# A change to a kernel

A Trainium2 kernel in raw Bass. Each change is traced through the code before it is run; then its result is given, and at the end why.

## The inputs

From the reference program:

~~~python
D_MODEL = 1024
BATCH = 1
SEQ = 256
DEPTH = 2
N_META = 16
CONV_GROUPS = 8
CONV_GROUP_DIM = 64
D_CONV = CONV_GROUPS * CONV_GROUP_DIM
CONV_WIDTH = 3
MLA_HEADS = 8
QK_NOPE = 64
QK_ROPE = 32
V_HEAD = 64
Q_LORA = 256
KV_LORA = 128
D_MLA = MLA_HEADS * V_HEAD
ROPE_BASE = 10000.0
Q_BLOCK = 128
NEG_INF = -1e30
D_FF = 2816
N_BRANCH = 2
ALPHA = (2 * DEPTH) ** 0.25
BETA = (8 * DEPTH) ** -0.25
LN_EPS = 1e-5
RMS_EPS = 1e-6
IN_SPLITS = (D_CONV, D_CONV, D_CONV, Q_LORA, KV_LORA, QK_ROPE, D_MODEL, D_MODEL)
D_IN = sum(IN_SPLITS)
CHUNK = 64
N_BRANCH_2 = 3
POOL_GROUPS = 4
POOL_GW = 128
POOL_W = POOL_GROUPS * POOL_GW
POOL_WINDOWS = (2, 4, 8, 16)
ML_HEADS = 4
ML_DH = 128
ML_W = ML_HEADS * ML_DH
CONV_W = 4
FOX_HEADS = 8
FOX_DH = 64
FOX_W = FOX_HEADS * FOX_DH
N_EXPERTS = 8
TOP_K = 2
D_FF_EXPERT = 3584
MOE_BLOCK = 128
NORM_EPS = 1e-6
IN_SIZES = (POOL_W, ML_W, ML_W, ML_W, ML_W, ML_HEADS, ML_HEADS, FOX_W, FOX_W, FOX_W, FOX_HEADS, N_BRANCH_2 * D_MODEL)
def setup_inputs(seed=0):
    out = dict(first_inputs(seed))
    for name, value in second_inputs(seed + 1).items():
        if name != "x":
            out[name + "_2"] = value
    return out
def setup_inputs(seed=0):
    import zlib
    import numpy as np
    out = dict(_drawn_inputs(seed))
    spreads = {}
    factors = {'mix_b_gate': 8.0,
     'q_norm_g': 8.0,
     'kv_norm_g': 6.786,
     'ml_b_i_2': 64.0,
     'moe_b_router_2': 3.671}
    for name, (base, spread) in spreads.items():
        noise = np.random.default_rng([zlib.crc32(name.encode()), seed]).standard_normal(out[name].shape)
        drawn = base * np.exp(spread * noise) if base else spread * noise
        out[name] = __import__('jax').numpy.asarray(drawn.astype(out[name].dtype))
    for name, factor in factors.items():
        out[name] = (out[name] * factor).astype(out[name].dtype)
    return out
~~~

## The kernel

This version passes the check below. Parts that the changes do not touch are left out, as marked.

~~~python
from contextlib import ExitStack
import numpy as np
import concourse.bass as bass
from concourse import mybir
F32 = mybir.dt.float32
F16 = mybir.dt.float16
U32 = mybir.dt.uint32
I32 = mybir.dt.int32
ALU = mybir.AluOpType
ACT = mybir.ActivationFunctionType
AX = mybir.AxisListType
P = 128
D = 1024
KC = D // P
SEQ = 256
META = 16
T1 = SEQ + META
T2 = SEQ
DEPTH = 2
FF = 2816
FC = FF // P
FFE = 3584
EC = FFE // P
EXPERTS = 8
HEADS1 = 8
NOPE, ROPE, VH = 64, 32, 64
# ... lines 27 to 29 left out
ALPHA = (2 * DEPTH) ** 0.25
LN_EPS, RMS_EPS = 1e-5, 1e-6
NEG = -1e30
WS = 64.0
UNW = 1.0 / WS
SLOTS = 4
# ... lines 36 to 45 stand in the diff
        self.first, self.units, self.size, self.base, self.after, self.gates = first, units, size, base, after, gates
def schedule(rows, first, vec, act, gates, behind):
    out = {}
    sizes = [size for _, units, size, _, _, _ in rows for _ in range(units)] + behind
    at = 0
    for name, units, size, who, outputs, up in rows:
        out[name] = Phase(first + at, units, size, vec if who == "vec" else act, sizes[at + units:at + units + 2], gates)
        at += units
        vec += outputs if who == "vec" else 0
        act += outputs if who == "act" else 0
        gates += outputs if up else 0
    return out, first + at, vec, act, gates
# ... lines 58 to 69 left out
MIX2 = [
    ("values", 4, UNIT, "act", 4, False),
    ("small", 1, KC * 16, "act", 1, False),
    ("plain", 10, UNIT, "act", 10, False),
    ("gated", 14, UNIT, "act", 14, False),
    ("group", 1, 4 * P, "act", 2, False),
    ("branch", KC, 12 * P, "vec", KC, False),
# ... lines 77 to 91 stand in the diff
LAT_SQUARED, LAT_SUMMED, LAT_ROOT, LAT_NORMED, LAT_HI, LAT_LO = 2, 3, 5, 6, 8, 9
C1 = {"ln_g": 0, "ln_b": 24, "gate_b": 48, "conv": 64, "q_g": 76, "kv_g": 78}
N1 = 79
C2 = {"mix_g": 0, "pool_s": 8, "conv": 12, "ml_g": 44, "ffn_g": 48}
# ... lines 96 to 102 left out
def over_units(eng, phase, quads, body, loop=True):
    trips = phase.units // SLOTS if loop else 0
    if trips > 1:
        with eng.Fori(0, trips) as trip:
            for j in range(SLOTS):
                body(trip, j, phase.first + j, quads + trip)
    else:
        trips = 0
    for u in range(trips * SLOTS, phase.units):
        body(u // SLOTS, u % SLOTS, phase.first + u % SLOTS, quads + u // SLOTS)
def over_units_ahead(eng, phase, quads, split, take, loop=True):
    same = phase.after == [phase.size, phase.size]
    inner = phase.units if same else max(phase.units - AHEAD, 0)
    trips = inner // SLOTS if loop else 0
    def step(trip, j, q, size, take_first=False):
        g = phase.first + j
        if take_first:
            take(trip, j, g, q)
        if size:
            split(g + AHEAD, q, size)
        if not take_first:
            take(trip, j, g, q)
    if trips > 1:
        with eng.Fori(0, trips) as trip:
            for j in range(SLOTS):
                step(trip, j, quads + trip, phase.size)
    else:
        trips = 0
    for u in range(trips * SLOTS, phase.units):
        late = u + AHEAD - phase.units
# ... lines 133 to 138 stand in the diff
    k = Core()
    def sb(name, shape, dt):
        return ctx.enter_context(nc.sbuf_tensor(name, shape, dt))
    def sem(name):
        return ctx.enter_context(nc.semaphore(name))
    k.w32 = sb("w32", [P, SLOTS, UNIT], F32)
    k.w_hi = sb("w_hi", [P, SLOTS, UNIT], F16)
    k.w_lo = sb("w_lo", [P, SLOTS, UNIT], F16)
    k.h = sb("h", [P, KC, T1], F32)
    k.x_hi = sb("x_hi", [P, KC, T1], F16)
    k.x_lo = sb("x_lo", [P, KC, T1], F16)
    k.sq = sb("sq", [P, KC, T1], F32)
    ff = sb("ff", [P, EC * T2], F32)
# ... lines 152 to 155 left out
    k.a_hi3 = ff[:, 0:EC * P // 2].bitcast(F16).rearrange("p (c t) -> p c t", t=P)
    k.a_lo3 = ff[:, EC * P // 2:EC * P].bitcast(F16).rearrange("p (c t) -> p c t", t=P)
# ... lines 158 to 161 left out
    k.qkc = ff[:, 0:8 * T2].rearrange("p (c t) -> p c t", t=T2)
    k.vtok = ff[:, 8 * T2:16 * T2].rearrange("p (t n) -> p t n", n=4 * T2)
    k.tap = ff[:, 16 * T2:24 * T2].rearrange("p (c t) -> p c t", t=T2)
    mix = sb("mix", [P, 48 * T2], F32)
    k.mix1 = mix[:, 0:32 * T1].rearrange("p (c t) -> p c t", t=T1)
    k.vt1 = mix[:, 32 * T1:32 * T1 + 3 * 512].rearrange("p (b n) -> p b n", n=512)
    k.mix2 = mix[:, :].rearrange("p (c t) -> p c t", t=T2)
    k.tokens = mix[:, 0:3 * D].rearrange("p (b n) -> p b n", n=D)
# ... lines 170 to 190 stand in the diff
    k.pr = ff[:, at:at + BUFS * T1].rearrange("p (b t) -> p b t", t=T1)
    at += BUFS * T1
    k.pt = ff[:, at:at + 2 * 432].rearrange("p (b t) -> p b t", t=432)
# ... lines 194 to 213 left out
    k.gates = sb("gates", [P, 2, EXPERTS], F32)
    k.member = sb("member", [P, 2, EXPERTS], F32)
    k.sel = sb("sel", [P, 2, EXPERTS], F32)
    k.slot_gate = sb("slot_gate", [P, EXPERTS], F32)
    k.gate_now = sb("gate_now", [P, 1], F32)
# ... lines 219 to 221 left out
    k.slot_col = sb("slot_col", [P, 1], F32)
    k.ms = sb("ms", [P, 2, 4], F32)
    k.rows = sb("rows", [N1, P], F32)
    k.col = sb("col", [P, N1], F32)
# ... lines 226 to 238 left out
    k.icnt = sb("icnt", [P, 4, 16], F32)
    k.eidx = sb("eidx", [P, EXPERTS], F32)
    k.eps = sb("eps", [P, 3], F32)
# ... lines 242 to 247 stand in the diff
    k.unit_done = sem("unit_done")
    k.vec_evac = sem("vec_evac")
    k.act_evac = sem("act_evac")
    k.silu_ready = sem("silu_ready")
    k.ff_ready = sem("ff_ready")
# ... lines 253 to 283 left out
    k.scored = sem("scored")
# ... lines 285 to 293 left out
    k.merged_ready = sem("merged_ready")
# ... lines 295 to 319 left out
    k.choice_ready = sem("choice_ready")
    k.more_ready = sem("more_ready")
    k.slots_ready = sem("slots_ready")
    k.hi_gathered = sem("hi_gathered")
    k.lo_gathered = sem("lo_gathered")
    k.xe_hi_ready = sem("xe_hi_ready")
# ... lines 326 to 331 stand in the diff
    k.row_ready = sem("row_ready")
    k.lg_ready = sem("lg_ready")
    k.lg_exped = sem("lg_exped")
# ... lines 335 to 340 left out
    k.sp_steps = sem("sp_steps")
    k.pool_steps = sem("pool_steps")
# ... lines 343 to 346 left out
def sp_program(sp, k, i, out):
    def slot(g, q, shape_a, src_a, shape_b=None, src_b=None):
        s = g % SLOTS
        sp.wait_ge(k.parts_ready, q * SLOTS + (g + 1))
        sp.sem_inc(k.sp_steps, 1)
        lo = 0
        for (c, n), src in ((shape_a, src_a), (shape_b, src_b)):
            dst = k.w32[:, s, lo:lo + c * n].rearrange("p (c n) -> p c n", n=n)
            sp.dma_start(dst, src).then_inc(k.loaded[s], 16)
            lo += c * n
    def chunks(w, c0, c, n0, n):
        return w[c0 * P:(c0 + c) * P, :][:, bass.ds(n0, n)].rearrange("(c p) n -> p c n", p=P)
    def up(phase, q, w_gate, w_up, gate0, up0):
        def unit(trip, j, g, q):
            u = (trip * SLOTS + j) * P
            slot(g, q, (KC, P), chunks(w_gate, 0, KC, u + gate0, P), (KC, P), chunks(w_up, 0, KC, u + up0, P))
        over_units(sp, phase, q, unit)
    def down(phase, q, w, fc):
        half, part = fc // 2, fc // 4
        cut = [(0, part), (part, half - part)]
        def unit(trip, j, g, q):
            m = (trip * 2 + j // 2) * P
            at = (j % 2) * half
            (a0, an), (b0, bn) = cut
            slot(g, q, (an, P), chunks(w, at + a0, an, m, P), (bn, P), chunks(w, at + b0, bn, m, P))
        over_units(sp, phase, q, unit)
    def wide(phase, q, w, col):
        def unit(trip, j, g, q):
            c = col(trip, j)
            slot(g, q, (KC // 2, 256), chunks(w, 0, KC // 2, c, 256), (KC // 2, 256), chunks(w, KC // 2, KC // 2, c, 256))
# ... lines 377 to 386 left out
        for at, u in enumerate(WIN_ORDER):
# ... lines 388 to 403 left out
    for l in range(DEPTH):
# ... lines 405 to 415 left out
        def branch2(trip, j, g, q):
            m = (trip * SLOTS + j) * P
            slot(g, q, (4, P), chunks(i["w_br_pool_2"][l], 0, 4, m, P), (4, P), chunks(i["w_br_ml_2"][l], 0, 4, m, P))
            dst = k.w32[:, g % SLOTS, 8 * P:12 * P].rearrange("p (c n) -> p c n", n=P)
            sp.dma_start(dst, chunks(i["w_br_fox_2"][l], 0, 4, m, P)).then_inc(k.fox_loaded[g % SLOTS], 16)
        over_units(sp, s["branch"], 0, branch2)
        wide(s["wout"], 0, i["w_out_2"][l], lambda t, j: (t * SLOTS + j) * 256)
# ... lines 423 to 439 stand in the diff
    with sp.If(more > 0):
        moe_round(1)
def act_program(act, k, i, out):
    def split(g, q, size):
        s = g % SLOTS
        act.wait_ge(k.loaded[s], (q + g // SLOTS) * 32 + 32)
        if size == 12 * P:
            layer = 0 if g < S21["values"].first else 1
            first = (S20, S21)[layer]["branch"].first
            act.wait_ge(k.fox_loaded[s], (q + (g - first) // SLOTS + 2 * layer) * 16 + 16)
        act.wait_ge(k.unit_done, q * SLOTS + (g + 1))
        act.activation(k.w_hi[:, s, 0:size], k.w32[:, s, 0:size], ACT.Copy, scale=WS).then_inc(k.hi_ready, 1)
    def unit_used(g, q):
        act.wait_ge(k.unit_done, q * SLOTS + (g + 1 + SLOTS))
    def up(phase, q, vec0, gates0, t, loop=True):
        def take(trip, j, g, q):
            o = trip * SLOTS + j
            unit_used(g, q)
            act.wait_ge(k.vec_evac, vec0 + o + (phase.base + 1))
            act.activation(k.silu[:, j % 2, 0:t], k.ps[:, 2 * (j % 2), 0:t], ACT.Silu, scale=UNW).then_inc(k.silu_ready, 1)
        over_units_ahead(act, phase, q, split, take, loop)
# ... lines 461 to 464 left out
    def layer_norm(n, b0):
# ... lines 466 to 471 left out
        for c in range(KC):
            act.wait_ge(k.ln_scaled, n * KC + (c + 1))
            act.activation(k.x_hi[:, c, :], k.sq[:, c, :], ACT.Identity, bias=k.col[:, b0 + c:b0 + c + 1]).then_inc(k.x_hi_ready, 1)
# ... lines 475 to 537 left out
        for name, src, n in (("ln_g", i["ln_g"][l].rearrange("i (c p) -> (i c) p", p=P), 24),
                             ("ln_b", i["ln_b"][l].rearrange("i (c p) -> (i c) p", p=P), 24),
                             ("gate_b", i["mix_b_gate"][l].rearrange("i (c p) -> (i c) p", p=P), 16),
                             ("conv", i["conv_w"][l].rearrange("i (c p) -> (i c) p", p=P), 12),
                             ("q_g", i["q_norm_g"][l].rearrange("(c p) -> c p", p=P), 2),
                             ("kv_g", i["kv_norm_g"][l].rearrange("(c p) -> c p", p=P), 1)):
# ... lines 544 to 612 left out
    for l in range(DEPTH):
# ... lines 614 to 641 left out
        def take_gated(trip, j, g, q):
# ... lines 643 to 645 left out
            act.activation(k.mix2[:, bass.ds(c, 2), :], k.ps[:, b:b + 2, 0:T2], ACT.Sigmoid, scale=UNW).then_inc(k.act_evac, 1)
        over_units_ahead(act, s["gated"], 0, split, take_gated)
        act.wait_ge(k.taps_ready, l + 1)
        act.activation(k.qkc[:, :, :], k.qkc[:, :, :], ACT.Silu).then_inc(k.qk_ready, 1)
        g = s["group"].first
        split(g + AHEAD, 0, s["group"].after[1])
        act.wait_ge(k.unit_done, g + 1 + SLOTS)
# ... lines 653 to 663 left out
        act.activation(k.sq[:, 4:8, 0:T2], halves(k.ps[:, 6:8, :]), ACT.Sqrt, bias=k.eps[:, 1:2], scale=float(D) / P).then_inc(k.ml_std, 1)
        def ml_high(n):
            if n == ML_HI:
                act.wait_ge(k.ml_ready, l + 1)
                act.activation(k.y_hi[:, 1, :, 0:T2], k.sq[:, 0:4, 0:T2], ACT.Copy).then_inc(k.ml_hi, 1)
        heads(i0 + 8, h0 + ML_HEADS, QB2, FOX_HEADS, softmax_exp, 0, softmax_norm, DEPTH * 24 + l * 2 * FOX_HEADS, behind=ml_high)
        for c in range(4):
            act.wait_ge(k.heads_summed, h0 + ML_HEADS + 4 * (c // 2) + 4)
            act.activation(k.y_hi[:, 2, c, 0:T2], k.ps[:, 2 + c // 2, (c % 2) * T2:(c % 2 + 1) * T2], ACT.Copy).then_inc(k.y_hi_ready, 1)
        ahead_only(s["branch"], 0)
        ahead_only(s["wout"], 0)
        act.wait_ge(k.vec_evac, s["wout"].base + 4 + 2)
        rms_norm(2 * l + 1, to_parts=l == 0)
        if l == 0:
# ... lines 678 to 717 stand in the diff
    for b in range(2):
        act.activation(k.squares[:, b, :], y[:, b, :], ACT.Square, accum_out=k.ms[:, b, 0:1])
    act.drain()
    act.activation(k.ms[:, :, 1], k.ms[:, :, 0], ACT.Sqrt, bias=k.eps[:, 1:2], scale=1.0 / D).then_inc(k.final_std, 1)
    for b in range(2):
        act.wait_ge(k.row_ready, b + 1)
        act.dma_start(out[0, b * P:(b + 1) * P, :], k.out_rows[:, b, :]).then_inc(k.stored, 16)
    act.wait_ge(k.stored, 32)
def vec_program(vec, k, i, out):
    def split(g, q, size):
        s = g % SLOTS
        vec.wait_ge(k.hi_ready, q * SLOTS + (g + 1))
        vec.scalar_tensor_tensor(k.w_lo[:, s, 0:size], k.w32[:, s, 0:size], WS, k.w_hi[:, s, 0:size],
                                 ALU.mult, ALU.subtract).then_inc(k.parts_ready, 1)
    def unit_used(g, q):
        vec.wait_ge(k.unit_done, q * SLOTS + (g + 1 + SLOTS))
    def ahead_only(phase, q):
        over_units_ahead(vec, phase, q, split, lambda trip, j, g, q: None)
    def up(phase, q, gates0, t, factor):
        def take(trip, j, g, q):
            o, b = trip * SLOTS + j, j % 2
            vec.wait_ge(k.silu_ready, gates0 + o + (phase.gates + 1))
            vec.wait_ge(k.ff_ready, gates0 + o + (phase.gates + 1))
            vec.scalar_tensor_tensor(k.prod[:, b, 0:t], k.silu[:, b, 0:t], factor * UNW, k.ps[:, 2 * b + 1, 0:t],
                                     ALU.mult, ALU.mult).then_inc(k.vec_evac, 1)
        over_units_ahead(vec, phase, q, split, take)
    def down(phase, q, add):
        def take(trip, j, g, q):
            if (j % 2) == 1:
                unit_used(g, q)
                add(trip * 2 + j // 2, k.ps[:, 2 * (j // 2), :])
        over_units_ahead(vec, phase, q, split, take)
    def add_scaled(m, acc):
        vec.scalar_tensor_tensor(k.h[:, bass.ds(m, 1), :], k.h[:, bass.ds(m, 1), :], WS * ALPHA, acc[:, 0:T1].unsqueeze(1),
                                 ALU.mult, ALU.add).then_inc(k.vec_evac, 1)
# ... lines 753 to 909 left out
    for l in range(DEPTH):
# ... lines 911 to 954 left out
        def ml_outputs(n):
# ... lines 956 to 960 left out
            if n == ML_SCALED:
# ... lines 962 to 966 left out
                vec.tensor_tensor(k.sq[:, 0:4, 0:T2], k.sq[:, 0:4, 0:T2], k.mix2[:, 20:24, :], ALU.mult).then_inc(k.ml_ready, 1)
            if n == ML_LO:
                vec.wait_ge(k.ml_hi, l + 1)
                vec.tensor_tensor(k.y_lo[:, 1, :, 0:T2], k.sq[:, 0:4, 0:T2], k.y_hi[:, 1, :, 0:T2], ALU.subtract).then_inc(k.ml_parts, 1)
        heads(i0 + 2 * ML_HEADS, QB2, FOX_HEADS, fox_mask, softmax_norm, behind=ml_outputs)
        vec.wait_ge(k.act_evac, s["group"].base + 2 + 2)
# ... lines 973 to 975 left out
        for c in range(4):
            vec.wait_ge(k.y_hi_ready, (DEPTH + l) * 4 + 2 * (c // 2) + 2)
            a = vec.tensor_tensor(k.y_lo[:, 2, c, 0:T2], k.ps[:, 2 + c // 2, (c % 2) * T2:(c % 2 + 1) * T2], k.y_hi[:, 2, c, 0:T2], ALU.subtract)
        a.then_inc(k.y_ready, 1)
        def take_branch2(trip, j, g, q):
# ... lines 981 to 985 left out
            a.then_inc(k.vec_evac, 1)
# ... lines 987 to 993 left out
            vec.tensor_tensor(k.x_lo[:, bass.ds(m, 1), 0:T2], k.prod[:, 1:2, 0:T2], k.x_hi[:, bass.ds(m, 1), 0:T2], ALU.subtract).then_inc(k.merged_ready, 1)
        over_units_ahead(vec, s["branch"], 0, split, take_branch2)
        def take_wout(trip, j, g, q):
            c, b = (trip * SLOTS + j) * 2, 2 * (j % 2)
            unit_used(g, q)
            x = k.h[:, bass.ds(c, 2), META:T1]
            vec.scalar_tensor_tensor(x, k.ps[:, b:b + 2, 0:T2], UNW, x, ALU.mult, ALU.add).then_inc(k.vec_evac, 1)
# ... lines 1001 to 1011 stand in the diff
    vec.drain()
    for b in range(2):
        vec.max(k.top[:, b, :], k.lg[:, b, :])
# ... lines 1015 to 1017 left out
    vec.tensor_tensor(k.rt[:, :, 0], k.top[:, :, 1], k.top[:, :, 0], ALU.subtract).then_inc(k.lg_ready, 1)
# ... lines 1019 to 1025 left out
    vec.tensor_tensor(k.member[:, :, :], k.ga[:, :, :], k.gb[:, :, :], ALU.add).then_inc(k.member_ready, 1)
# ... lines 1027 to 1039 left out
    vec.tensor_tensor(k.sel[:, :, :], k.member[:, :, :], k.ps[:, 5, 0:2 * EXPERTS].rearrange("p (b e) -> p b e", e=EXPERTS), ALU.mult).then_inc(k.sel_ready, 1)
    def dispatch(r):
        first = SPREAD[r]
        spread = halves(k.ps[:, first:first + 4, :])
        vec.drain()
        for b in range(2):
            for e in range(EXPERTS):
                vec.tensor_scalar(k.to_slot[:, b, e, :], k.slots[:, :], float(P * r), k.sel[:, b, e:e + 1], ALU.add, ALU.is_equal)
        if r == 0:
            vec.wait_ge(k.xt_hi_ready, 1)
            vec.tensor_tensor(k.xt_lo[:, :, :], k.ps[:, 0:4, :].rearrange("p (b c) n -> p b (c n)", b=2), k.xt_hi[:, :, :], ALU.subtract).then_inc(k.xt_ready, 1)
# ... lines 1051 to 1094 stand in the diff
    vec.reciprocal(k.ms[:, :, 2], k.ms[:, :, 1])
    vec.drain()
    y = k.ps[:, 4:8, :].rearrange("p (b c) n -> p b (c n)", b=2)
    for b in range(2):
        vec.scalar_tensor_tensor(k.out_rows[:, b, :], y[:, b, :], k.ms[:, b, 2:3], k.final_g, ALU.mult, ALU.mult).then_inc(k.row_ready, 1)
def pool_program(pool, k, i, out):
    def up(phase, vec0, t, a_hi, a_lo):
        def take(trip, j, g, q):
            o, b = trip * SLOTS + j, j % 2
            pool.wait_ge(k.vec_evac, vec0 + o + (phase.base + 2 + 1))
            pool.sem_inc(k.pool_steps, 1)
            pool.tensor_copy(a_hi[:, bass.ds(o, 1), :], k.prod[:, b:b + 1, 0:t])
            pool.drain()
            pool.tensor_tensor(a_lo[:, bass.ds(o, 1), :], k.prod[:, b:b + 1, 0:t], a_hi[:, bass.ds(o, 1), :], ALU.subtract).then_inc(k.ff_ready, 1)
        over_units(pool, phase, 0, take)
    n_const = 0
    for dst, src in ((k.tri, "c_tri"), (k.ntri, "c_ntri"), (k.mask, "c_mask"), (k.rot, "c_rot")):
        pool.dma_start(dst[:, :], i[src]).then_inc(k.const_loaded, 16)
        n_const += 1
    for dst, src in ((k.cos[64:96, :], i["c_cos"]), (k.sin[64:96, :], i["c_sin"]), (k.place[:, :, :], i["c_place"]),
# ... lines 1115 to 1120 left out
        pool.dma_start(dst, src).then_inc(k.const_loaded, 16)
        n_const += 1
    for name, c0, n in (("ml_b_i_2", 0, 4), ("ml_b_f_2", 4, 4), ("fox_b_f_2", 8, 8)):
        pool.dma_start(k.gbias[:, :, c0:c0 + n], i[name].rearrange("(a l) n -> a l n", a=1).broadcast_to([P, DEPTH, n])).then_inc(k.const_loaded, 16)
        n_const += 1
    assert n_const == N_CONST
    for name, n in (("mix_g", 8), ("pool_s", 4), ("ml_g", 4), ("ffn_g", 8)):
        src = {"mix_g": "mix_norm_g_2", "pool_s": "pool_scale_2", "ml_g": "ml_norm_g_2", "ffn_g": "ffn_norm_g_2"}[name]
        pool.dma_start(k.rows2[C2[name]:C2[name] + n, :, :], i[src].rearrange("l (c p) -> c l p", p=P)).then_inc(k.rows2_loaded, 16)
# ... lines 1130 to 1154 left out
    for l in range(DEPTH):
        s = S20 if l == 0 else S21
        pool.wait_ge(k.act_evac, s["plain"].base + 10 + 2)
# ... lines 1158 to 1180 left out
        for n in range(4):
            src = (k.pb, k.pa)[n % 2]
# ... lines 1183 to 1185 left out
        for n in range(4):
            src = (k.pb, k.pa)[n % 2]
            pool.tensor_tensor(src[:, n, z:z + T2], src[:, n, z:z + T2], k.mix2[:, n, :], ALU.subtract)
        pool.drain()
        for n in range(4):
            src = (k.pb, k.pa)[n % 2]
            pool.tensor_copy(k.y_hi[:, 2, n, 0:T2], src[:, n, z:z + T2])
        pool.drain()
        for n in range(4):
            src = (k.pb, k.pa)[n % 2]
            a = pool.tensor_tensor(k.y_lo[:, 2, n, 0:T2], src[:, n, z:z + T2], k.y_hi[:, 2, n, 0:T2], ALU.subtract)
# ... lines 1197 to 1205 stand in the diff
    with pool.If(more > 0):
        moe_round(1)
def pe_program(pe, k, i, out):
    def parts(acc, w_hi, w_lo, x_hi, x_lo, first, last):
        pe.matmul(acc, w_hi, x_hi, start=first, stop=False)
        pe.matmul(acc, w_hi, x_lo, start=False, stop=False)
        return pe.matmul(acc, w_lo, x_hi, start=False, stop=last)
    def chain(acc, s, tiles, x_hi, x_lo, first=True, last=True, ready=None):
        for n, (c, m, kc) in enumerate(tiles):
            if ready is not None:
                pe.wait_ge(k.x_ready, ready + (kc + 1))
# ... lines 1217 to 1219 left out
    def stand_alone():
        pe.sem_inc(k.pe_steps, 1)
    def weights(g, q):
        pe.wait_ge(k.parts_ready, q * SLOTS + (g + 1 + SLOTS))
    def all_out(vec, act):
        pe.wait_ge(k.vec_evac, vec)
        pe.wait_ge(k.act_evac, act)
    def up(phase, q, vec0, x_hi, x_lo, t, ready=None):
        def unit(trip, j, g, q):
            s, b = g % SLOTS, 2 * (j % 2)
            weights(g, q)
            pe.wait_ge(k.vec_evac, vec0 + (trip * SLOTS + j) + (phase.base + 1))
            for n in range(2):
                a = chain(k.ps[:, b + n, 0:t], s, [(n * D + kc * P, P, kc) for kc in range(KC)], x_hi, x_lo,
                          ready=ready if n == 0 and j == 0 else None)
            a.then_inc(k.unit_done, 1)
        over_units(pe, phase, q, unit)
    def down(phase, q, vec0, gates, a_hi, a_lo, t, fc):
        half = fc // 2
        def unit(trip, j, g, q):
            second = j % 2
            weights(g, q)
            pe.wait_ge(k.ff_ready, gates + (2 + (1 + second) * half))
            if not second:
                pe.wait_ge(k.vec_evac, vec0 + (trip * 2 + j // 2) + (phase.base + 1))
            chain(k.ps[:, 2 * (j // 2), 0:t], g % SLOTS, [(c * P, P, second * half + c) for c in range(half)], a_hi, a_lo,
                  first=not second, last=bool(second)).then_inc(k.unit_done, 1)
        over_units(pe, phase, q, unit)
    def wide(phase, q, evac, evac0, x_hi, x_lo, t, ready=None, behind=None):
        def unit(trip, j, g, q):
            s, b = g % SLOTS, 2 * (j % 2)
            weights(g, q)
            pe.wait_ge(evac, evac0 + (trip * SLOTS + j) + (phase.base + 1))
            for n in range(2):
                a = chain(k.ps[:, b + n, 0:t], s, [(kc * 256 + n * P, P, kc) for kc in range(KC)], x_hi, x_lo,
                          ready=ready if n == 0 and j == 0 and (behind is None or trip == 0) else None)
            a.then_inc(k.unit_done, 1)
            if behind is not None:
                behind(trip * SLOTS + j)
        over_units(pe, phase, q, unit, loop=behind is None)
# ... lines 1260 to 1311 left out
        for b, (at, n) in enumerate(((0, META), (META, P), (META + P, P))):
            a = pe.transpose(k.ps[:, 4 + c % 4, at:at + n], k.tokens[0:n, b, c * P:(c + 1) * P], k.ident[0:n, 0:n])
        a.then_inc(k.turned, 1)
    with pe.Fori(0, DEPTH) as l:
# ... lines 1316 to 1335 left out
        x_hi, x_lo = k.y_hi[:, 2], k.y_lo[:, 2]
# ... lines 1337 to 1372 left out
        for b, (first, n, _) in enumerate(QB1):
            acc_free(o)
            acc, t = k.ps[0:n, 2 * (o % 2), :], slice(first, first + n)
# ... lines 1376 to 1409 left out
    x_hi, x_lo = k.x_hi[:, :, 0:T2], k.x_lo[:, :, 0:T2]
    for l in range(DEPTH):
# ... lines 1412 to 1466 left out
        def fox_score(h, j, b, first, queries, keys):
            if (h, j) == (1, 0):
                pe.wait_ge(k.ml_std, l + 1)
            acc = k.ps[:, 4 + b, 0:keys]
# ... lines 1471 to 1488 left out
        def branch2(trip, j, g, q):
# ... lines 1490 to 1495 left out
            a.then_inc(k.unit_done, 1)
        over_units(pe, s["branch"], 0, branch2)
        pe.wait_ge(k.merged_ready, (DEPTH + l) * KC + KC)
# ... lines 1499 to 1503 left out
    for c in range(KC):
        pe.wait_ge(k.rms_scaled, (2 * DEPTH - 1) * KC + c + 1)
# ... lines 1506 to 1529 left out
                              x[:, t, e:e + 1].broadcast_to([P, P]), k.ident[:, :], start=True, stop=True)
        return a
    y = k.ps[:, 4:8, :].rearrange("p b n -> p (b n)")
# ... lines 1533 to 1578 stand in the diff
        gather(k.xt_lo, 0).then_inc(k.lo_gathered, 1)
    def moe_round(r):
        spread_columns(k.sel, SPREAD[r]).then_inc(k.sel_spread, 1)
# ... lines 1582 to 1584 left out
        pe.wait_ge(k.choice_ready, r + 1)
        spread_columns(k.gates, SPREAD[r]).then_inc(k.gate_spread, 1)
        pe.wait_ge(k.slots_ready, r + 1)
        if r == 0:
            start_experts_sum()
# ... lines 1590 to 1597 stand in the diff
    with pe.If(more > 0):
        moe_round(1)
    for b in range(4):
        a = pe.matmul(k.ps[:, 4 + b, :], k.zeros[:, 0:P], k.zeros, start=False, stop=True)
    a.then_inc(k.all_added, 1)
def build(nc, i, out):
    with ExitStack() as ctx:
        k = allocate(nc, ctx)
        block = ctx.enter_context(nc.Block())
        @block.sync
        def _(sp):
            sp_program(sp, k, i, out)
        @block.scalar
        def _(act):
            act_program(act, k, i, out)
        @block.vector
        def _(vec):
            vec_program(vec, k, i, out)
        @block.gpsimd
        def _(pool):
            pool_program(pool, k, i, out)
        @block.tensor
        def _(pe):
            pe_program(pe, k, i, out)
def constants():
# ... lines 1623 to 1625 left out
    half = ROPE // 2
# ... lines 1627 to 1659 left out
~~~

## The check

Each version is built for the chip and then run in the instruction-level simulator with its race detector on. The run must end, and the outputs must be finite and agree with the reference within bounds. A version can fail by a data race, a semaphore race, a deadlock, NaN or inf, wrong values, a read of memory that it has not written, or a refusal by the build. The simulator fills memory that was never written with NaN and refuses most reads of bytes that still belong to an earlier tile.

## Change 1, to the kernel above

~~~diff
--- before.py
+++ after.py
@@ -36,10 +36,17 @@
 AHEAD = 2
 BUFS = 3
 UNIT = 16 * P
-DOWN_COLS = 256
-DOWN_BLOCKS = D // DOWN_COLS
-DOWN_GROUPS = 4
-HI_GATHERED, HI_TAKEN, LO_GATHERED, LO_TAKEN = (0, 3), (1, 0), (1, 3), (2, 0)
+E_SLOTS = 6
+E_AHEAD = 3
+BLOCK = 512
+BLOCKS = FFE // BLOCK
+BLOCK_CHUNKS = BLOCK // P
+UP_UNITS = 4 * BLOCKS
+DOWN_UNITS = EC // 2
+E_UNITS = UP_UNITS + DOWN_UNITS
+assert E_UNITS % E_SLOTS == 0
+HI_GATHERED, HI_TAKEN, LO_GATHERED, LO_TAKEN = UP_UNITS + 2, UP_UNITS + 3, UP_UNITS + 6, UP_UNITS + 7
+SUM_ADDED = 1
 SPREAD = (4, 0)
 class Phase:
     def __init__(self, first, units, size, base, after, gates):
@@ -77,15 +84,11 @@
     ("wout", 4, UNIT, "vec", 4, False),
 ]
 DENSE2 = [("up", FC, UNIT, "vec", FC, True), ("down", 2 * KC, FC // 2 * P, "vec", KC, False)]
-EXPERT2 = [("up", EC, UNIT, "vec", EC, True), ("down", DOWN_BLOCKS * DOWN_GROUPS, EC // DOWN_GROUPS * DOWN_COLS, "vec", 0, False)]
 S1, L_UNITS, L_VEC, L_ACT, L_GATES = schedule(ROWS1, 0, 0, 0, 0, [UNIT, UNIT])
 S20, g_, v_, a_, s_ = schedule(MIX2 + DENSE2, DEPTH * L_UNITS, DEPTH * L_VEC, DEPTH * L_ACT, DEPTH * L_GATES, [UNIT, UNIT])
 V_LAYER1 = v_
-S21, E_FIRST, E_VEC, E_ACT, E_GATES = schedule(MIX2, g_, v_, a_, s_, [UNIT, UNIT])
-SE, g_, _, _, _ = schedule(EXPERT2, E_FIRST, E_VEC, E_ACT, E_GATES, [UNIT, UNIT])
-E_UNITS = g_ - E_FIRST
-SE_LAST, _, _, _, _ = schedule(EXPERT2, E_FIRST, E_VEC, E_ACT, E_GATES, [0, 0])
-assert L_UNITS % SLOTS == 0 and E_UNITS % SLOTS == 0
+S21, E_FIRST, E_VEC, E_ACT, E_GATES = schedule(MIX2, g_, v_, a_, s_, [0, 0])
+assert L_UNITS % SLOTS == 0
 V_END0 = S21["branch"].base
 A_PER2 = 4 + 1 + 10 + 14 + 2
 WIN_ORDER = [6, 7, 0, 1, 2, 3, 4, 5, 8, 9, 10, 11, 12, 13, 14, 15]
@@ -133,6 +136,11 @@
         step(u // SLOTS, u % SLOTS, quads + u // SLOTS, phase.size if late < 0 else phase.after[late], take_first=late == AHEAD - 1)
 def halves(banks):
     return banks.rearrange("p b (h t) -> p (b h) t", t=T2)
+def expert_units(split, take, last):
+    for u in range(E_UNITS):
+        if u + E_AHEAD < E_UNITS or not last:
+            split(u + E_AHEAD)
+        take(u)
 class Core:
     pass
 def allocate(nc, ctx):
@@ -170,21 +178,37 @@
     k.xt_hi = mix[:, 0:D].bitcast(F16).rearrange("p (b n) -> p b n", n=D)
     k.xt_lo = mix[:, D:2 * D].bitcast(F16).rearrange("p (b n) -> p b n", n=D)
     k.to_slot = mix[:, 2 * D:3 * D].bitcast(F16).rearrange("p (b e s) -> p b e s", b=2, s=P)
-    k.to_token = mix[:, 3 * D:4 * D].bitcast(F16).rearrange("p (e t) -> p e t", t=T2)
-    k.d_hi = mix[:, 4 * D:4 * D + DOWN_COLS // 2].bitcast(F16)
-    k.d_lo = mix[:, 4 * D + DOWN_COLS // 2:4 * D + DOWN_COLS].bitcast(F16)
-    at = 4 * D + DOWN_COLS
+    at = 3 * D + (EXPERTS + 1) * T2 // 2
+    k.to_token = mix[:, 3 * D:at].bitcast(F16).rearrange("p (e t) -> p e t", t=T2)
+    k.d_hi = mix[:, at:at + D // 2].bitcast(F16)
+    k.d_lo = mix[:, at + D // 2:at + D].bitcast(F16)
+    at += D
     k.final_g = mix[:, at:at + D]
-    k.out_rows = mix[:, at + D:at + 3 * D].rearrange("p (b n) -> p b n", n=D)
-    k.squares = mix[:, at + 3 * D:at + 5 * D].rearrange("p (b n) -> p b n", n=D)
-    k.zeros = mix[:, at + 5 * D:at + 5 * D + 256].bitcast(F16)
+    k.zeros = mix[:, at + D:at + D + 256].bitcast(F16)
+    at += D + 256
+    more32 = [mix[:, at + j * UNIT:at + (j + 1) * UNIT] for j in range(2)]
+    at += 2 * UNIT
+    free = EC * P
+    more16 = [ff[:, free + j * UNIT // 2:free + (j + 1) * UNIT // 2].bitcast(F16) for j in range(3)]
+    more16.append(mix[:, at:at + UNIT // 2].bitcast(F16))
+    assert free + 3 * UNIT // 2 <= EC * T2 and at + UNIT // 2 <= 48 * T2
+    k.e_w32 = [k.w32[:, j, :] for j in range(SLOTS)] + more32
+    k.e_hi = [k.w_hi[:, j, :] for j in range(SLOTS)] + more16[0:2]
+    k.e_lo = [k.w_lo[:, j, :] for j in range(SLOTS)] + more16[2:4]
+    k.out_rows = k.w32[:, 0, :].rearrange("p (b n) -> p b n", n=D)
+    k.squares = k.w32[:, 1, :].rearrange("p (b n) -> p b n", n=D)
     k.prod = sb("prod", [P, 2, T1], F32)
     k.tmp = sb("tmp", [P, 3, T1], F32)
     k.silu = k.tmp[:, 0:2, :]
     k.y_hi = sb("y_hi", [P, 3, 4, T1], F16)
     k.y_lo = sb("y_lo", [P, 3, 4, T1], F16)
-    k.pa = sb("pa", [P, 4, T1 + 2], F32)
-    k.pb = sb("pb", [P, 4, T1 + 2], F32)
+    pa = sb("pa", [P, 4 * (T1 + 2)], F32)
+    pb = sb("pb", [P, 4 * (T1 + 2)], F32)
+    k.pa = pa[:, :].rearrange("p (c t) -> p c t", t=T1 + 2)
+    k.pb = pb[:, :].rearrange("p (c t) -> p c t", t=T1 + 2)
+    k.e_silu = pa[:, 0:2 * BLOCK].rearrange("p (b n) -> p b n", n=BLOCK)
+    k.e_prod = pb[:, 0:2 * BLOCK].rearrange("p (b n) -> p b n", n=BLOCK)
+    k.scratch = k.y_hi[:, :, :, :].rearrange("p a c t -> p (a c t)")[:, 0:EXPERTS * T2].rearrange("p (e t) -> p e t", t=T2)
     at = 2 * n
     k.sc = ff[:, at:at + BUFS * T1].rearrange("p (b t) -> p b t", t=T1)
     at += BUFS * T1
@@ -242,6 +266,7 @@
     k.warm = sb("warm", [P, 1], F32)
     k.ps = ctx.enter_context(nc.psum_tensor("ps", [P, 8, 512], F32))
     k.loaded = [sem(f"loaded{j}") for j in range(SLOTS)]
+    k.e_loaded = [sem(f"e_loaded{j}") for j in range(E_SLOTS)]
     k.fox_loaded = [sem(f"fox_loaded{j}") for j in range(SLOTS)]
     k.hi_ready = sem("hi_ready")
     k.parts_ready = sem("parts_ready")
@@ -326,6 +351,7 @@
     k.xe_ready = sem("xe_ready")
     k.down_hi_ready = sem("down_hi_ready")
     k.down_ready = sem("down_ready")
+    k.sum_added_to = sem("sum_added_to")
     k.all_added = sem("all_added")
     k.final_g_loaded = sem("final_g_loaded")
     k.final_std = sem("final_std")
@@ -423,17 +449,22 @@
         if l == 0:
             up(s["up"], 0, i["ff_w_gate_2"][0], i["ff_w_up_2"][0], 0, 0)
             down(s["down"], 0, i["ff_w_down_2"][0], FC)
+    def expert_slot(u, q, c, n, src):
+        s = u % E_SLOTS
+        sp.wait_ge(k.parts_ready, q * E_UNITS + (E_FIRST + SLOTS + u + 1 - E_SLOTS))
+        sp.sem_inc(k.sp_steps, 1)
+        sp.dma_start(k.e_w32[s].rearrange("p (c n) -> p c n", n=n), src).then_inc(k.e_loaded[s], 16)
     def moe_round(r):
         with sp.Fori(0, EXPERTS) as e:
-            q = (e + r * EXPERTS) * (E_UNITS // SLOTS)
-            up(SE["up"], q, i["moe_w_gate_2"][0][e], i["moe_w_up_2"][0][e], 0, 0)
-            w = i["moe_w_down_2"][0][e]
-            n = EC // DOWN_GROUPS
-            def unit(trip, j, g, q):
-                c, col = n * j, trip * DOWN_COLS
-                slot(g, q, (n // 2, DOWN_COLS), chunks(w, c, n // 2, col, DOWN_COLS),
-                     (n - n // 2, DOWN_COLS), chunks(w, c + n // 2, n - n // 2, col, DOWN_COLS))
-            over_units(sp, SE["down"], q, unit)
+            q = e + r * EXPERTS
+            for u in range(UP_UNITS):
+                w = (i["moe_w_gate_2"], i["moe_w_up_2"])[u // 2 % 2][0][e]
+                half = KC // 2
+                expert_slot(u, q, half, BLOCK, chunks(w, u % 2 * half, half, u // 4 * BLOCK, BLOCK))
+            for d in range(DOWN_UNITS):
+                expert_slot(UP_UNITS + d, q, 2, D, chunks(i["moe_w_down_2"][0][e], 2 * d, 2, 0, D))
+    sp.wait_ge(k.parts_ready, E_FIRST + SLOTS)
+    sp.wait_ge(k.merged_ready, 2 * DEPTH * KC)
     moe_round(0)
     sp.wait_ge(k.more_ready, 1)
     more = sp.value_load(k.more[0:1, 0:1], min_val=0, max_val=1)
@@ -678,40 +709,52 @@
             up(s["up"], 0, 0, s["up"].gates, T2)
             ahead_only(s["down"], 0)
     act.dma_start(k.final_g, i["final_norm_g_2"].rearrange("(a n) -> a n", a=1).broadcast_to([P, D])).then_inc(k.final_g_loaded, 16)
+    def expert_split(u, q):
+        s = u % E_SLOTS
+        act.wait_ge(k.e_loaded[s], q * (16 * E_UNITS // E_SLOTS) + (16 * (u // E_SLOTS) + 16))
+        act.wait_ge(k.unit_done, q * E_UNITS + (E_FIRST + SLOTS + u + 1 - E_SLOTS))
+        act.activation(k.e_hi[s], k.e_w32[s], ACT.Copy, scale=WS).then_inc(k.hi_ready, 1)
     act.activation(k.warm[:, :], k.eps[:, 0:1], ACT.Exp)
+    act.wait_ge(k.unit_done, E_FIRST + SLOTS)
+    for u in range(E_AHEAD):
+        expert_split(u, 0)
     act.wait_ge(k.lg_ready, 1)
     act.activation(k.rt[:, :, 1], k.rt[:, :, 0], ACT.Exp).then_inc(k.lg_exped, 1)
     act.wait_ge(k.xt_turned, 1)
     act.activation(k.xt_hi[:, :, :], k.ps[:, 0:4, :].rearrange("p (b c) n -> p b (c n)", b=2), ACT.Copy).then_inc(k.xt_hi_ready, 1)
     def take_gathered(n):
         act.wait_ge(k.hi_gathered, n + 1)
-        act.activation(k.x_hi[:, :, 0:P], k.ps[:, 2:4, :].rearrange("p b (c s) -> p (b c) s", s=P), ACT.Copy).then_inc(k.xe_hi_ready, 1)
-    def expert(r, e, sched, last):
-        n = e + r * EXPERTS
-        q = n * (E_UNITS // SLOTS)
-        up(sched["up"], q, n * EC, None, P, loop=False)
-        act.activation(k.gate_now[:, :], k.slot_gate[:, bass.ds(e, 1)], ACT.Copy)
-        act.drain()
-        def take_block(trip, j, g, q):
-            if (trip, j) == HI_TAKEN and not last:
-                take_gathered(n + 1)
-            if j == DOWN_GROUPS - 1:
-                unit_used(g, q)
-                act.activation(k.d_hi, k.ps[:, trip % 2, 0:DOWN_COLS], ACT.Copy, scale=k.gate_now[:, 0:1]).then_inc(k.down_hi_ready, 1)
-        over_units_ahead(act, sched["down"], q, split, take_block, loop=False)
+        act.activation(k.x_hi[:, :, 0:P], k.ps[:, 0:2, :].rearrange("p b (c s) -> p (b c) s", s=P), ACT.Copy).then_inc(k.xe_hi_ready, 1)
+    def expert(r, e, last):
+        q = e + r * EXPERTS
+        def take(u):
+            b = u // 4 % 2
+            if u < UP_UNITS and u % 4 == 1:
+                act.wait_ge(k.unit_done, q * E_UNITS + (E_FIRST + SLOTS + u + 1))
+                act.wait_ge(k.vec_evac, q * BLOCKS + (E_VEC + 2 + u // 4 - 1))
+                act.activation(k.e_silu[:, b, :], k.ps[:, 2 * b, :], ACT.Silu, scale=UNW).then_inc(k.silu_ready, 1)
+            if u == UP_UNITS:
+                act.activation(k.gate_now[:, :], k.slot_gate[:, bass.ds(e, 1)], ACT.Copy)
+            if u == HI_TAKEN and not last:
+                take_gathered(q + 1)
+            if u == E_UNITS - 1:
+                act.wait_ge(k.unit_done, q * E_UNITS + (E_FIRST + SLOTS + E_UNITS))
+                act.wait_ge(k.sum_added_to, e + (r * (EXPERTS + 1) + 1))
+                act.activation(k.d_hi, k.ps[:, 2:4, :].rearrange("p b n -> p (b n)"), ACT.Copy, scale=k.gate_now[:, 0:1]).then_inc(k.down_hi_ready, 1)
+        expert_units(lambda u: expert_split(u, q), take, last)
     def moe_round(r):
+        if r:
+            for u in range(E_AHEAD):
+                expert_split(u, r * EXPERTS)
         take_gathered(r * EXPERTS)
         act.wait_ge(k.slots_ready, r + 1)
         with act.Fori(0, EXPERTS - 1) as e:
-            expert(r, e, SE, last=False)
-        expert(r, EXPERTS - 1, SE_LAST, last=True)
+            expert(r, e, last=False)
+        expert(r, EXPERTS - 1, last=True)
     moe_round(0)
     act.wait_ge(k.more_ready, 1)
     more = act.value_load(k.more[0:1, 0:1], min_val=0, max_val=1)
     with act.If(more > 0):
-        q1 = EXPERTS * (E_UNITS // SLOTS)
-        split(E_FIRST, q1, UNIT)
-        split(E_FIRST + 1, q1, UNIT)
         moe_round(1)
     act.wait_ge(k.all_added, 1)
     y = k.ps[:, 4:8, :].rearrange("p (b c) n -> p b (c n)", b=2)
@@ -1001,11 +1044,19 @@
         over_units_ahead(vec, s["wout"], 0, split, take_wout)
         vec.drain()
         if l == 1:
+            vec.memset(k.to_token[:, 0, :], 0.0)
+            vec.memset(k.d_hi, 0.0)
+            vec.memset(k.d_lo, 0.0).then_inc(k.down_ready, 1)
             vec.memset(k.zeros, 0.0).then_inc(k.zeros_set, 1)
         rms_norm(2 * l + 1, l, C2["ffn_g"], to_parts=l == 0)
         if l == 0:
             up(s["up"], 0, 0, T2, 1.0)
             down(s["down"], 0, add_plain)
+    def expert_split(u, q):
+        s = u % E_SLOTS
+        vec.wait_ge(k.hi_ready, q * E_UNITS + (E_FIRST + u + 1))
+        vec.scalar_tensor_tensor(k.e_lo[s], k.e_w32[s], WS, k.e_hi[s], ALU.mult, ALU.subtract).then_inc(k.parts_ready, 1)
+    expert_split(0, 0)
     vec.wait_ge(k.routed, 1)
     vec.tensor_tensor(k.lg[:, :, :], k.ps[:, 6:8, 0:EXPERTS],
                       k.rb[:, :].unsqueeze(1).broadcast_to([P, 2, EXPERTS]), ALU.add)
@@ -1051,44 +1102,55 @@
         vec.wait_ge(k.sel_spread, r + 1)
         if r == 0:
             vec.tensor_reduce(k.most[:, :], spread, AX.XY, ALU.max)
-        vec.tensor_scalar(k.to_token[:, :, :], spread, -float(P * r), k.slot_col[:, 0:1], ALU.add, ALU.is_equal).then_inc(k.choice_ready, 1)
+        vec.tensor_scalar(k.to_token[:, 1:1 + EXPERTS, :], spread, -float(P * r), k.slot_col[:, 0:1], ALU.add, ALU.is_equal).then_inc(k.choice_ready, 1)
         if r == 0:
             vec.drain()
             vec.tensor_scalar(k.more[:, :], k.most[:, :], float(P), None, ALU.is_gt).then_inc(k.more_ready, 1)
             take_gathered(r * EXPERTS)
+            expert_split(1, 0)
         vec.wait_ge(k.gate_spread, r + 1)
         for e in range(EXPERTS):
-            a = vec.scalar_tensor_tensor(k.squares[:, 0, e * P:e * P + T2 // 2].bitcast(F16), k.to_token[:, e, :], UNW, spread[:, e, :],
+            a = vec.scalar_tensor_tensor(k.scratch[:, e, :], k.to_token[:, 1 + e, :], UNW, spread[:, e, :],
                                          ALU.mult, ALU.mult, accum_out=k.slot_gate[:, e:e + 1])
         a.then_inc(k.slots_ready, 1)
         if r == 1:
             take_gathered(r * EXPERTS)
     def take_gathered(n):
         vec.wait_ge(k.lo_gathered, n + 1)
-        vec.tensor_copy(k.x_lo[:, :, 0:P], k.ps[:, 2:4, :].rearrange("p b (c s) -> p (b c) s", s=P)).then_inc(k.xe_ready, 1)
-    def expert(r, e, sched, last):
-        n = e + r * EXPERTS
-        q = n * (E_UNITS // SLOTS)
-        up(sched["up"], q, n * EC, P, 1.0)
-        def take_block(trip, j, g, q):
-            if (trip, j) == LO_TAKEN and not last:
-                take_gathered(n + 1)
-            if j == DOWN_GROUPS - 1:
-                vec.wait_ge(k.down_hi_ready, n * DOWN_BLOCKS + trip + 1)
-                vec.scalar_tensor_tensor(k.d_lo, k.ps[:, trip % 2, 0:DOWN_COLS], k.slot_gate[:, bass.ds(e, 1)], k.d_hi,
+        vec.tensor_copy(k.x_lo[:, :, 0:P], k.ps[:, 0:2, :].rearrange("p b (c s) -> p (b c) s", s=P)).then_inc(k.xe_ready, 1)
+    def expert(r, e, last):
+        q = e + r * EXPERTS
+        def take(u):
+            b = u // 4 % 2
+            if u < UP_UNITS and u % 4 == 3:
+                vec.wait_ge(k.unit_done, q * E_UNITS + (E_FIRST + SLOTS + u + 1))
+                vec.wait_ge(k.silu_ready, q * BLOCKS + (E_GATES + u // 4 + 1))
+                vec.wait_ge(k.ff_ready, q * BLOCKS + (E_GATES + u // 4 + 1))
+                vec.scalar_tensor_tensor(k.e_prod[:, b, :], k.e_silu[:, b, :], UNW, k.ps[:, 2 * b + 1, :],
+                                         ALU.mult, ALU.mult).then_inc(k.vec_evac, 1)
+            if u == LO_TAKEN and not last:
+                take_gathered(q + 1)
+            if u == E_UNITS - 1:
+                vec.wait_ge(k.down_hi_ready, q + 1)
+                vec.scalar_tensor_tensor(k.d_lo, k.ps[:, 2:4, :].rearrange("p b n -> p (b n)"), k.slot_gate[:, bass.ds(e, 1)], k.d_hi,
                                          ALU.mult, ALU.subtract).then_inc(k.down_ready, 1)
-        over_units_ahead(vec, sched["down"], q, split, take_block, loop=False)
+        expert_units(lambda u: expert_split(u, q), take, last)
     def moe_round(r):
+        if r:
+            vec.wait_ge(k.sum_added_to, r * (EXPERTS + 1))
+            vec.memset(k.d_hi, 0.0)
+            vec.memset(k.d_lo, 0.0).then_inc(k.down_ready, 1)
+            for u in range(E_AHEAD):
+                expert_split(u, r * EXPERTS)
         dispatch(r)
+        if not r:
+            expert_split(E_AHEAD - 1, 0)
         with vec.Fori(0, EXPERTS - 1) as e:
-            expert(r, e, SE, last=False)
-        expert(r, EXPERTS - 1, SE_LAST, last=True)
+            expert(r, e, last=False)
+        expert(r, EXPERTS - 1, last=True)
     moe_round(0)
     more = vec.value_load(k.more[0:1, 0:1], min_val=0, max_val=1)
     with vec.If(more > 0):
-        q1 = EXPERTS * (E_UNITS // SLOTS)
-        split(E_FIRST, q1, UNIT)
-        split(E_FIRST + 1, q1, UNIT)
         moe_round(1)
     vec.wait_ge(k.final_g_loaded, 16)
     vec.wait_ge(k.final_std, 1)
@@ -1197,9 +1259,18 @@
         a.then_inc(k.pool_ready, 1)
         if l == 0:
             up(s["up"], 0, T2, k.a_hi2, k.a_lo2)
+    def expert(q):
+        for block in range(BLOCKS):
+            b, rows = block % 2, slice(block * BLOCK_CHUNKS, (block + 1) * BLOCK_CHUNKS)
+            prod = k.e_prod[:, b, :].rearrange("p (c s) -> p c s", s=P)
+            pool.wait_ge(k.vec_evac, q * BLOCKS + (E_VEC + 2 + block + 1))
+            pool.sem_inc(k.pool_steps, 1)
+            pool.tensor_copy(k.a_hi3[:, rows, :], prod)
+            pool.drain()
+            pool.tensor_tensor(k.a_lo3[:, rows, :], prod, k.a_hi3[:, rows, :], ALU.subtract).then_inc(k.ff_ready, 1)
     def moe_round(r):
         with pool.Fori(0, EXPERTS) as e:
-            up(SE["up"], (e + r * EXPERTS) * EC, P, k.a_hi3, k.a_lo3)
+            expert(e + r * EXPERTS)
     moe_round(0)
     pool.wait_ge(k.more_ready, 1)
     more = pool.value_load(k.more[0:1, 0:1], min_val=0, max_val=1)
@@ -1533,46 +1604,66 @@
     def gather(x, e):
         for c in range(KC):
             for t in range(2):
-                a = pe.matmul(k.ps[:, 2 + c // 4, (c % 4) * P:(c % 4 + 1) * P], x[:, t, c * P:(c + 1) * P],
+                a = pe.matmul(k.ps[:, c // 4, (c % 4) * P:(c % 4 + 1) * P], x[:, t, c * P:(c + 1) * P],
                               k.to_slot[:, t, bass.ds(e, 1), :], start=t == 0, stop=t == 1)
         return a
-    def expert(r, e, sched, last):
-        n = e + r * EXPERTS
-        q = n * (E_UNITS // SLOTS)
-        pe.wait_ge(k.xe_ready, n + 1)
+    def add_expert(added, e):
+        pe.wait_ge(k.down_ready, added)
         stand_alone()
-        up(sched["up"], q, n * EC, k.x_hi[:, :, 0:P], k.x_lo[:, :, 0:P], P)
-        chunks = EC // DOWN_GROUPS
-        def unit(trip, j, g, q):
-            s = g % SLOTS
-            weights(g, q)
-            if trip == 0:
-                pe.wait_ge(k.ff_ready, n * EC + (sched["up"].gates + 2 + (j + 1) * chunks))
-            if trip < 2 and j == 0:
-                pe.wait_ge(k.vec_evac, n * EC + (sched["down"].base + 1))
-            acc = k.ps[:, trip % 2, 0:DOWN_COLS]
-            for c in range(chunks):
-                ff, w = j * chunks + c, slice(c * DOWN_COLS, (c + 1) * DOWN_COLS)
-                pe.matmul(acc, k.a_hi3[:, ff, :], k.w_hi[:, s, w], start=ff == 0, stop=False)
-                pe.matmul(acc, k.a_lo3[:, ff, :], k.w_hi[:, s, w], start=False, stop=False)
-                a = pe.matmul(acc, k.a_hi3[:, ff, :], k.w_lo[:, s, w], start=False, stop=ff == EC - 1)
+        for t in range(2):
+            for x in (k.d_hi, k.d_lo):
+                for n in range(2):
+                    a = pe.matmul(y[:, t * D + n * BLOCK:t * D + (n + 1) * BLOCK],
+                                  k.to_token[:, bass.ds(e, 1), t * P:(t + 1) * P].rearrange("p a t -> p (a t)"),
+                                  x[:, n * BLOCK:(n + 1) * BLOCK], start=False, stop=False)
+        a.then_inc(k.sum_added_to, 1)
+    def expert(r, e, last):
+        q = e + r * EXPERTS
+        added = e + (r * (EXPERTS + 1) + 1)
+        half = KC // 2
+        pe.wait_ge(k.xe_ready, q + 1)
+        stand_alone()
+        def expert_weights(u):
+            pe.wait_ge(k.parts_ready, q * E_UNITS + (E_FIRST + SLOTS + u + 1))
+        for u in range(UP_UNITS):
+            s, block, second = u % E_SLOTS, u // 4, u % 2
+            bank = 2 * (block % 2) + u // 2 % 2
+            expert_weights(u)
+            if block >= 2 and u % 4 == 0:
+                pe.wait_ge(k.vec_evac, q * BLOCKS + (E_VEC + 2 + block - 1))
+            for c in range(BLOCK_CHUNKS):
+                for kc in range(half):
+                    w = slice(kc * BLOCK + c * P, kc * BLOCK + (c + 1) * P)
+                    a = parts(k.ps[:, bank, c * P:(c + 1) * P], k.e_hi[s][:, w], k.e_lo[s][:, w],
+                              k.x_hi[:, second * half + kc, 0:P], k.x_lo[:, second * half + kc, 0:P],
+                              second == 0 and c == 0 and kc == 0, second == 1 and c == BLOCK_CHUNKS - 1 and kc == half - 1)
             a.then_inc(k.unit_done, 1)
-            if trip and j == 0:
-                add_block(trip - 1)
-            if (trip, j) == HI_GATHERED and not last:
+            if u == SUM_ADDED:
+                add_expert(added, e)
+        for d in range(DOWN_UNITS):
+            u = UP_UNITS + d
+            s = u % E_SLOTS
+            expert_weights(u)
+            if d == 0:
+                pe.wait_ge(k.vec_evac, q * BLOCKS + (E_VEC + 2 + BLOCKS - 1))
+            if 2 * d % BLOCK_CHUNKS == 0:
+                pe.wait_ge(k.ff_ready, q * BLOCKS + (E_GATES + 2 + d // 2 + 1))
+            for c in range(2):
+                ff = 2 * d + c
+                for n in range(2):
+                    acc, w = k.ps[:, 2 + n, :], slice(c * D + n * BLOCK, c * D + (n + 1) * BLOCK)
+                    pe.matmul(acc, k.a_hi3[:, ff, :], k.e_hi[s][:, w], start=ff == 0, stop=False)
+                    pe.matmul(acc, k.a_lo3[:, ff, :], k.e_hi[s][:, w], start=False, stop=False)
+                    a = pe.matmul(acc, k.a_hi3[:, ff, :], k.e_lo[s][:, w], start=False, stop=ff == EC - 1)
+            a.then_inc(k.unit_done, 1)
+            if u == HI_GATHERED and not last:
+                pe.wait_ge(k.vec_evac, q * BLOCKS + (E_VEC + 2 + BLOCKS))
+                stand_alone()
                 gather(k.xt_hi, e + 1).then_inc(k.hi_gathered, 1)
-            if (trip, j) == LO_GATHERED and not last:
-                pe.wait_ge(k.xe_hi_ready, n + 2)
+            if u == LO_GATHERED and not last:
+                pe.wait_ge(k.xe_hi_ready, q + 2)
                 stand_alone()
                 gather(k.xt_lo, e + 1).then_inc(k.lo_gathered, 1)
-        def add_block(block):
-            pe.wait_ge(k.down_ready, n * DOWN_BLOCKS + block + 1)
-            for t in range(2):
-                for x in (k.d_hi, k.d_lo):
-                    pe.matmul(y[:, block * DOWN_COLS + t * D:(block + 1) * DOWN_COLS + t * D],
-                              k.to_token[:, bass.ds(e, 1), t * P:(t + 1) * P].rearrange("p a t -> p (a t)"), x, start=False, stop=False)
-        over_units(pe, sched["down"], q, unit, loop=False)
-        add_block(DOWN_BLOCKS - 1)
     def gather_first(r):
         gather(k.xt_hi, 0).then_inc(k.hi_gathered, 1)
         pe.wait_ge(k.xe_hi_ready, r * EXPERTS + 1)
@@ -1590,8 +1681,9 @@
         else:
             gather_first(r)
         with pe.Fori(0, EXPERTS - 1) as e:
-            expert(r, e, SE, last=False)
-        expert(r, EXPERTS - 1, SE_LAST, last=True)
+            expert(r, e, last=False)
+        expert(r, EXPERTS - 1, last=True)
+        add_expert(r * (EXPERTS + 1) + EXPERTS + 1, EXPERTS)
     moe_round(0)
     pe.wait_ge(k.more_ready, 1)
     more = pe.value_load(k.more[0:1, 0:1], min_val=0, max_val=1)
~~~

### Trace

1. Hunks in order.
   - Constants: 6 weight slots, 3 ahead, BLOCK 512, BLOCKS 7, UP_UNITS 28, DOWN_UNITS 14, E_UNITS 42. HI at 30/31, LO at 34/35.
   - Schedule: EXPERT2 goes; S21 ends with `[0, 0]`.
   - Allocation: to_token gets 9 entries; d_hi/d_lo are D wide. Slots 4 and 5 lie in mix and ff. out_rows/squares move into w32, e_silu/e_prod into pa/pb, scratch into y_hi.
   - Semaphores: e_loaded[6], sum_added_to.
   - SP: expert_slot. ACT and vector: expert_split, expert.
   - Vector: memsets of to_token[0], d_hi and d_lo.
   - Pool: 512-column blocks.
   - PE: gather to banks 0-1, up in 0-3, down in 2-3, add_expert one expert late into 4-7.

2. Spaces, in fp32 columns. mix has 48*256 = 12288.
   - to_token 3072:4224, d_hi to 4736, d_lo to 5248, final_g to 6272, zeros to 6528.
   - more32 to 8576 and 10624, more16[3] to 11648. This fits.
   - ff has 7168: a_hi3/a_lo3 take 3584, three halves end at 6656.
   - pa is 4*274 = 1096 against 1024 needed. y_hi has 3264 fp16 against 2048. w32[:, 0, :] is 2048 = 2*D. No view overlaps a live one.

3. Can SP's DMA into e_w32[4] (mix 6528:8576) hit live layer gates? SP first waits `k.merged_ready, 2 * DEPTH * KC` = 32. PE's own wait for l=1 is (2+1)*8+8 = 32, the last merge. The merge body is partly left out, but merged_ready is on its final x_lo write. `parts_ready, E_FIRST + SLOTS` means every earlier split is done, so w32 slots 0-3 are free despite the change from modulo 4 to modulo 6.

4. Slot counts. parts_ready and unit_done carry an offset of SLOTS (`weights` waits g+1+SLOTS).
   - SP for u waits E_FIRST+4+u+1-6, the parts of unit u-6. ACT waits unit_done of u-6 before writing e_hi.
   - e_loaded: 42/6 = 7 loads per expert. u=0, q=0 waits 16; u=41 waits 16*6+16 = 112. Split 44 uses slot 2 and waits 112q+128, the next expert's first load there.
   - The vector engine waits q*42+E_FIRST+u+1 on hi_ready, which has no offset. e_lo is free because ACT waited for unit_done first.
   - One slot never has two DMAs in flight: the reload follows parts_ready, which follows ACT's wait.

5. The first three units. ACT waits `unit_done, E_FIRST + SLOTS` (all old units done) and splits 0, 1, 2. The vector engine splits 0 before `routed`, 1 in dispatch, 2 after it. Loop step u splits u+3. The last expert stops at 41, and round 1 splits 0-2 again on both engines. Each unit is split once.

6. Up products. u=0,1 fill the gate bank with the two K halves, u=2,3 the up bank. The start flag is set only at second==0, c==0, kc==0. Does the missing start for c=1..3 add stale data? The Trainium skill's PSUM page says the first flag clears bits over the whole 2 KiB bank, and later matmuls overwrite where the bit is clear and add where it is set. Columns 128:512 are overwritten once, then accumulated. Stop appears only on the last column chunk; that page gives it no hardware effect. Weight slice kc*512+c*128 matches the `(c n)` layout with n=512.

7. Seven blocks is odd, so block 6 and the next expert's block 0 both use b=0. Does the distance-two wait miss this? ACT's silu for the next block 0 waits vec_evac = (q+1)*7+E_VEC+1, which leaves block 6 uncovered. But ACT has already waited for unit_done of unit 41 in its d_hi step, and PE at d=12 waited ff_ready for block 6, which follows the pool's read and the vector engine's evacuation. e_silu[0] is free. The vector write to e_prod[0] follows down_hi_ready, hence the same chain.

8. Bank reuse.
   - Blocks 2..6 wait vec_evac count block-1, meaning block-2 is evacuated.
   - Down in banks 2-3 waits count 6, which includes block 5.
   - Hi gather at u=30 into banks 0-1 waits all 7; block 6's silu read came before its evacuation. Lo gather waits xe_hi_ready q+2.
   - The next block 0 waits xe_ready. The next block 1 writes banks 2-3 after add_expert at u=1 waited down_ready, so both readers of the down sum are finished. No bank is shared in time.

9. Delayed sum. Expert e adds to_token[e], which holds expert e-1; index 0 is zero, and index 8 is added after the loop. down_ready: memset gives 1, expert e gives e+2; the add waits e+1, the final one 9. Round 1's memset gives 10, and added = 0+9+1 = 10. sum_added_to: ACT waits e+1 before overwriting d_hi; round 1's memset waits 9. `vec.memset(k.d_hi, 0.0)` and to_token[0] precede the incrementing memset on a FIFO engine, so these bytes are written.

10. Deadlock test. PE of the next expert at u=1 needs down_ready from vector step 41.
    - That step first needs hi of split 44, whose ACT wait is unit 38 and whose load needs parts 38.
    - ACT step 41 needs unit 41 and the sum added at u=1 of the current expert. Both lie behind PE.
    - PE units 42 and 43 were split at vector steps 39 and 40. xe_ready comes from step 35, which needs the gather at PE u=34, which needs ACT step 31, whose split waits unit 28. No cycle.

11. The removed `act.drain()` after gate_now. It is written at u=28 and read as scale at u=41. Between them ACT's split of unit 32 increments hi_ready, then parts, unit_done and ACT's wait for unit 41 follow. A real completion chain covers it, given ACT's FIFO.

12. dispatch. to_token[1:9] is written, choice_ready leads to gate_spread, then the scratch products read it: ordered by the round trip. In round 1 the spread uses banks 0-3; the final add waited down_ready, so their readers are done. Gather into 0-1 follows slots_ready. Round 0's gather_first call and its wait are left out.

13. Down: w = c*1024+n*512, ff = 2d+c, start at ff 0, stop at 27. ff_ready wait at even d is 2+d/2+1, matching one increment per block with offset 2. UNW is applied in silu, in the product and in slot_gate, so scales match. Pool overwrites a_hi3 for the next expert only after that expert's up units, behind PE's down reads.

14. The final out_rows and squares in w32 slots 0 and 1 are written after all_added; all loads and splits precede it.

15. No fault followed from the printed lines. The riskiest access is the reuse of banks 2-3 and the b=0 buffers across experts, closed by `pe.wait_ge(k.down_ready, added)` and the ff_ready wait of block 6. Remaining doubt is in left-out aliases of mix or ff and in stop covering only part of a bank. The forecast is a pass.

Verdict before the run: it passes the check (chance of passing: 77 in 100).

### Result

The version passed the check. It also gave the right result on a Trainium2 chip.

## Why change 1 passed

A near version failed with a data race:

~~~text
RaceCondition: Single-core race (core 0)
WRITE(ff) without proper synchronization with prior op READ(ff) which is PE instruction #2482, but this WRITE is only synchronized with PE instructions through #2481.
Prior Instruction I-10780 :  PE Matmult out=[dt.float32@ps_set+2560:[[4096, 128], [1, 256]]] in=[dt.float32@ff_set+2176:[[7168, 96], [1, 256]], dt.float32@ff_set+128:[[7168, 96], [1, 128]]] start_tensor_calc=True stop_tensor_calc=True tile_size=(128, 128) tile_position=(0, 0)  update:S[scored]++1
[cut]
~~~

From that version to this one:

~~~diff
--- before.py
+++ after.py
@@ -179,7 +179,6 @@
     k.xt_lo = mix[:, D:2 * D].bitcast(F16).rearrange("p (b n) -> p b n", n=D)
     k.to_slot = mix[:, 2 * D:3 * D].bitcast(F16).rearrange("p (b e s) -> p b e s", b=2, s=P)
-    n = (EXPERTS + 1) * T2 // 2
-    k.to_token = mix[:, 3 * D:3 * D + n].bitcast(F16).rearrange("p (e t) -> p e t", t=T2)
-    at = 3 * D + n
+    at = 3 * D + (EXPERTS + 1) * T2 // 2
+    k.to_token = mix[:, 3 * D:at].bitcast(F16).rearrange("p (e t) -> p e t", t=T2)
     k.d_hi = mix[:, at:at + D // 2].bitcast(F16)
     k.d_lo = mix[:, at + D // 2:at + D].bitcast(F16)
~~~

The easy place to break is a Python name in `allocate`. Further down, outside the expert stage, `at = 2 * n` places `k.sc`, and after it `k.pr` and `k.pt`, inside `ff`. The line that sets `n` is left out. The passing version sizes the new table without that name: `at = 3 * D + (EXPERTS + 1) * T2 // 2`. So `n` keeps its earlier value.

The near version wrote `n = (EXPERTS + 1) * T2 // 2`, which is 9 * 256 / 2 = 1152. `k.sc` then began at ff column 2304 and covered 3 * 272 = 816 columns, up to 3120. The message's PE matmul, which updates `scored`, reads `ff_set+2176` for 256 columns, that is 2176:2432. This crosses 2304:2432. The cut message does not print the write's range, but it is likely a softmax write into `k.sc`, ordered only through PE instruction #2481 while the reader is #2482.

The deciding rule is Python's rebinding of a local name, seen in the code; the race itself comes from the message. The read at 2176 = 8 * T1 suggests an earlier `n` of 2176 and `k.sc` at 4352, but that value is not printed.

The trace in hindsight. The trace forecast a pass without checking what the near run exposes. Step 2 summed the new views in `mix`, `ff`, `pa` and `y_hi` correctly, but did not look at `at = 2 * n`, whose placement depends on a name bound earlier. Steps 4, 7, 9 and 10 recount correctly: 42/6 = 7 loads per slot, seven blocks reusing b=0, sums waiting for 1 to 9 and then 10, and split 44 waiting for unit 38. Step 3 rested partly on the left-out merge body, step 12 on the left-out first gather, and step 2 on left-out `ff` views. The simulator run settles the doubts in step 15 about aliases and the stop flag for the simulator, and the reported chip run gave the right result.

To carry over. When a layout edit adds or drops a helper variable in a long allocation function, check every later use of that name, here `at = 2 * n`, and recompute the ranges placed from it, even for buffers of another stage.
